# Transformer block: two attention branches, routed mixture of experts, final norm

A Trainium2 kernel in Tile, and a series of changes to it. Each change is traced through the code, then its result is given.

The kernel processes 512 tokens of width 1024: two attention branches are merged through gates, projected into `acc`, and followed by 64 routed experts, six per token, plus a shared expert. Routing writes token and gate pairs into the DRAM tensor `table` with 24 indirect scatters issued from the Pool queue. `UNITS` adds up to 136 units of 32 rows, so the experts run as 34 tiles; for each tile `fetch` gathers rows of `h2d` into one of three `xg` buffers, PE transposes and multiplies them, and `combine` adds the results of tiles 0 to 32 to `acc`. From `order.__enter__()` on, SP issues in program order: it loads expert weights into six slots and copies rows of `table` into `tb`. The framework orders reads and writes of each tile and holds a new tile back until its slot is free, while `follow` adds compile-time edges between chosen instructions.

## The inputs

The reference program's inputs, by name, type and shape:

~~~text
x: float32 [1, 512, 1024]
c: float32 [1, 1024]
positions: int32 [1, 512]
w_mod: float32 [1, 1024, 6144]
b_mod: float32 [1, 6144]
g_mix_norm: float32 [1, 1024]
w_in: float32 [1, 1024, 4008]
b_forget: float32 [1, 8]
g_q_lat: float32 [1, 256]
w_q_up: float32 [1, 256, 768]
g_kv_lat: float32 [1, 128]
w_kv_up: float32 [1, 128, 1024]
w_o_mla: float32 [1, 512, 1024]
w_o_fox: float32 [1, 512, 1024]
w_out: float32 [1, 1024, 1024]
g_ffn_norm: float32 [1, 1024]
w_router: float32 [1, 1024, 64]
b_router: float32 [1, 64]
w_exp_gate: float32 [1, 64, 1024, 256]
w_exp_up: float32 [1, 64, 1024, 256]
w_exp_down: float32 [1, 64, 256, 1024]
w_sh_gate: float32 [1, 1024, 256]
w_sh_up: float32 [1, 1024, 256]
w_sh_down: float32 [1, 256, 1024]
g_final: float32 [1024]
~~~

## The kernel

This version passes the check below. Parts that the changes do not touch are left out, as marked.

~~~python
import math
from contextlib import ExitStack
import numpy as np
import concourse.bass as bass
import concourse.tile as tile
from concourse import mybir
from concourse.bass import ds
F32 = mybir.dt.float32
F32R = mybir.dt.float32r
BF = mybir.dt.bfloat16
I32 = mybir.dt.int32
I16 = mybir.dt.int16
U32 = mybir.dt.uint32
AF = mybir.ActivationFunctionType
ALU = mybir.AluOpType
AX = mybir.AxisListType
PSUM = bass.MemoryType.PSUM
DRAM = bass.MemoryType.DRAM
D = 1024
S = 512
NT = S // 128
KD = D // 128
EPS = 1e-6
NEG = -1e30
MAGIC = 12582912.0
MAN, WB, LASTM = ["DVE", "Pool", "Activation"], 1, 1
WARM = 11, 26, 10
FILL = (3, 3, 4, 2, 2, 1)
SEEDED, LAG = 2, 2
GUB, KS, DLAG = 2, 4, 2
F0 = 24
TG, NB, WIDE, NORD = 2, 1, 256, (0, 1)
SE = 2, 1, 1
PUSH, PUSH2 = (0, 1, 4), (0, 0, 2, 1)
EARLY = 1
SPL = (4, 7)
HOLD = 0
HREST = (1, 2, 3)
FOL = 1
SEQ = (((2, 3), ()), ((3, 3), ["n0"]), ((2, 2), ()), ((3, 2), ["s0", "n1", "r0", "g0"]), ((2, 1), ()),
       ((3, 1), ["s1", "p0", "r1", "g1"]), ((2, 0), ()),
       ((3, 0), ["n2", "n3", "c0", "p1", "s2", "s3", "c1", "r2", "r3", "h0"]))
REST_STEPS = ["g2", "p2", "p3", "c2"], ["g3", "c3"]
SEQ = [(p, [(t[0], int(t[1])) for t in todo]) for p, todo in SEQ]
PW = {0: 3, 1: 3}
CHM, SOC = 0, 1
ENTRY = "e1 g1 u1 f0 s2 s3 d1 f1 e3 g3 s4 u3 s5 s6 s7 s8"
BYACT, HALVES = 1, 2
MODS, GST, MODE = 2, 8, ["vvvvvvvv"] * 4
E0 = 4
UNITS = [3] * E0 + [4] + [3] * 10 + [2] * 41 + [1] * 8
def make_layout():
# ... lines 53 to 57 left out
    for group in (big, mid):
        spread += [((i + 0.5) / len(group), r) for i, r in enumerate(group)]
    ranks = head + [r for _, r in sorted(spread)] + small
    layout, at = [], 0
    for r in ranks:
        pieces, left = [], UNITS[r]
        while left:
            n = min(left, 4 - at % 4)
            pieces.append((at // 4, at % 4, n, UNITS[r] - left))
            at, left = at + n, left - n
        layout.append((r, pieces))
    assert at % 4 == 0
    return layout, at // 4
LAYOUT, TILES = make_layout()
def two_pi_parts():
    rest, parts = 2.0 * math.pi, []
    for _ in range(3):
        e = math.floor(math.log2(rest)) - 7
        q = math.floor(rest / 2.0 ** e) * 2.0 ** e
        parts.append(q)
        rest -= q
    return parts + [rest]
def build(ctx, tc, a, out, dbg=None):
    nc = tc.nc
    V, A, G, PE, SP = nc.vector, nc.scalar, nc.gpsimd, nc.tensor, nc.sync
    f = lambda ap: ap.bitcast(F32)
    def dump(name, ap):
        if dbg is not None and name in dbg:
            SP.dma_start(dbg[name], ap)
    def pool(name, bufs=1, stack=ctx, **kw):
        if kw.get("space") is not DRAM:
            kw["reuse_waits"] = "tile"
        return stack.enter_context(tc.tile_pool(name=name, bufs=bufs, **kw))
    const = pool("const")
    dram = pool("dram", space=DRAM)
    ident = const.tile([128, 128], F32, name="ident")
    G.memset(ident, 1.0)
    G.affine_select(ident, ident, [[1, 128]], ALU.is_equal, 0.0, base=0, channel_multiplier=-1)
    ones = const.tile([128, 128], F32, name="ones")
    G.memset(ones, 1.0)
    mh = const.tile([128, 4], F32, name="mh")
    G.memset(mh, -0.5)
    modd = dram.tile([6 * D], F32, name="modd")
# ... lines 101 to 103 left out
    identb = gp.tile([128, 128], BF, name="identb")
    V.tensor_copy(identb, ident)
    tri = gp.tile([128, 128], BF, name="tri")
    G.memset(tri, 0.0)
    G.affine_select(tri, tri, [[-1, 128]], ALU.is_ge, NEG, base=0, channel_multiplier=1)
    gates = [[gp.tile([128, S], F32, name=f"gate{j}{b}") for b in range(KD)] for j in range(2)]
    p1 = ExitStack()
    hpool = pool("hpool", stack=p1, side="right")
    hH = hpool.tile([128, KD, S], F32R, name="hH")
    hL = hpool.tile([128, KD, S], F32R, name="hL")
    cs = hpool.tile([128, 8, 32], F32, name="cs")
# ... lines 115 to 120 left out
    idle = o_p.tile([128, S], F32, name="idle", tag="oc")
    def warm(n):
        for _ in range(n):
            PE.matmul(idle[:, 0:128], ident, ident, start=True, stop=True)
    warm(WARM[0])
    def mm3(o, l, r, start, stop):
        PE.matmul(o, l[0], r[0], start=start, stop=False)
        PE.matmul(o, l[1], r[0], start=False, stop=False)
        return PE.matmul(o, l[0], r[1], start=False, stop=stop)
    def split(H, L, src, he, le):
        if he is A:
            A.copy(H, src)
        else:
            he.tensor_copy(H, src)
        return le.tensor_tensor(L, src, f(H), ALU.subtract)
# ... lines 136 to 140 left out
    def up_weights():
        wq = wup.tile([128, 2, 8, 96], F32, name="wq")
        SP.dma_start(wq, a["w_q_up"][0].rearrange("(k p) (h c) -> p k h c", p=128, c=96))
        wqH = wup.tile([128, 2, 8, 128], F32R, name="wqH")
        wqL = wup.tile([128, 2, 8, 128], F32R, name="wqL")
# ... lines 146 to 153 left out
        wk = wup.tile([128, 8, 128], F32, name="wk")
        SP.dma_start(wk, a["w_kv_up"][0].rearrange("p (h c) -> p h c", c=128))
        wkH = wup.tile([128, 2, 8, 64], F32R, name="wkH")
        wkL = wup.tile([128, 2, 8, 64], F32R, name="wkL")
# ... lines 158 to 161 left out
    def rope_tables():
        ropec = const.tile([128, 2], F32, name="ropec")
# ... lines 164 to 182 left out
    with ExitStack() as st:
        px = pool("px", 1, stack=st)
        crow = px.tile([128, 8], F32, name="crow")
        SP.dma_start(crow, a["c"].rearrange("o (p k) -> (o p) k", p=128))
        vec = px.tile([24, 128], F32, name="vec", tag="mk", bufs=2)
        SP.dma_start(vec[0:16], a["b_mod"][:, 0:2 * D].rearrange("o (r c) -> (o r) c", c=128))
        SP.dma_start(vec[16:24], a["g_mix_norm"].rearrange("o (r c) -> (o r) c", c=128))
        x = px.tile([128, NT, D], F32, name="x")
        wA = px.tile([128, KD, S], F32, name="wA")
        G.memset(wA[:, :, 456:512], 0.0)
        wG = wpool.tile([128, KD, 256], F32, name="wG", tag="raw")
        def load_k(k):
            w = px.tile([128, 8, 256], F32, name="wm", bufs=3)
# ... lines 196 to 207 left out
        ce = px.tile([128, 8], F32, name="ce")
# ... lines 209 to 213 left out
        sel4 = px.tile([128, 1], F32, name="sel4")
        V.tensor_reduce(sel4, ident[:, 0:128:32], AX.X, ALU.add)
        vps = tr_p.tile([128, S], F32, name="vps", tag="tr")
        PE.transpose(vps[:, 0:24], vec, ident[0:24, 0:24])
        vcol = px.tile([128, 24], F32, name="vcol")
# ... lines 219 to 221 left out
        heads = [mm_p.tile([128, S], F32, name=f"hd{j}", tag="mm") for j in range(3)]
        heads += [s_p.tile([128, S], F32, name=f"hd{j}", tag="s") for j in range(3, 5)]
        heads += [idle]
        ab = px.tile([128, 8, 2], F32, name="ab")
        mks, wks = {}, {}
        def mod_k(k):
            mp = tr_p.tile([128, S], F32, name="mp", tag="tr")
            for r in range(8):
                g = r % 4
                PE.matmul(mp[g * 32:(g + 1) * 32, 0:256], cs[:, r], wm[k][:, r], start=(r < 4), stop=(r >= 4))
            mks[k] = px.tile([128, 256], F32, name="mk", tag="mk", bufs=2)
            (A.copy if k else V.tensor_copy)(mks[k], mp[:, 0:256])
        def shift_k(k):
            mk = mks.pop(k)
            cp = tr_p.tile([128, S], F32, name="cp", tag="tr")
            for j in range(2):
                PE.matmul(cp[:, j:j + 1], mk[:, j * 128:(j + 1) * 128], sel4, start=True, stop=True)
            V.tensor_tensor(ab[:, k, 0:1], cp[:, 0:1], vcol[:, k:k + 1], ALU.add)
            V.tensor_scalar(ab[:, k, 1:2], cp[:, 1:2], vcol[:, 8 + k:9 + k], vcol[:, 16 + k:17 + k],
                            op0=ALU.add, op1=ALU.mult)
        def hidden_k(k):
            if k:
                shift_k(k)
            tp = tr_p.tile([128, S], F32, name="tp", tag="tr")
# ... lines 246 to 249 left out
            h = wpool.tile([128, S], F32, name="h", tag="t2")
            V.tensor_scalar(h, tp, ab[:, k, 1:2], ab[:, k, 0:1], op0=ALU.mult, op1=ALU.add)
            split(hH[:, k], hL[:, k], h, A, V)
        def weights_k(k):
            H = px.tile([128, 768], F32R, name="wkH", bufs=2)
            L = px.tile([128, 768], F32R, name="wkL", tag="wkL", bufs=2)
            split(H[:, 0:512], L[:, 0:512], wA[:, k], A, V)
            split(H[:, 512:768], L[:, 512:768], wG[:, k], A, G)
            wks[k] = H, L
        def heads_k(k, js):
            H, L = wks[k]
            for j in js:
                c = slice(j * 128, (j + 1) * 128)
                mm3(heads[j], (H[:, c], L[:, c]), (hH[:, k], hL[:, k]), k == 0, k == KD - 1)
# ... lines 264 to 269 left out
        ssq = px.tile([128, NT], F32, name="ssq")
        rstd = px.tile([128, NT], F32, name="rstd")
        for i in range(NT):
            sq = px.tile([128, D], BF, name="sq", tag="wkL", bufs=2)
# ... lines 274 to 302 left out
    def w_chunk(c0, n=256):
        w = wpool.tile([128, KD, n], F32, name="w", tag="raw")
        SP.dma_start(w, wiv[:, :, c0:c0 + n])
        return w
    def w_split(src):
        H = wpool.tile([128, KD, 128], F32R, name="wH", tag="wH")
        L = wpool.tile([128, KD, 128], F32R, name="wL", tag="wL")
        split(H, L, src, A, V)
        return H, L
    def proj(W):
        o = mm_p.tile([128, S], F32, name="o", tag="mm")
        for k in range(KD):
            mm3(o, (W[0][:, k], W[1][:, k]), (hH[:, k], hL[:, k]), k == 0, k == KD - 1)
        return o
    def mod_steps():
        def close(q, ms):
            bm = wpool.tile([64, S], F32, name="bm", tag="t2")
            for g in range(2):
                SP.dma_start(bm[g * 32:(g + 1) * 32], bass.AP(
                    tensor=a["b_mod"].tensor, offset=a["b_mod"].offset + q * D + g * 512, ap=[[0, 32], [1, 512]]))
            if q == 4:
                gf = wpool.tile([64, S], F32, name="gf", tag="t2")
                for g in range(2):
                    SP.dma_start(gf[g * 32:(g + 1) * 32], bass.AP(
                        tensor=a["g_ffn_norm"].tensor, offset=a["g_ffn_norm"].offset + g * 512,
                        ap=[[0, 32], [1, 512]]))
            mp = mm_p.tile([128, S], F32, name="mp", tag="mm")
            for g in range(2):
                PE.matmul(mp[g * 32:(g + 1) * 32], ones[:, 0:32], ms[:, g * 512:(g + 1) * 512], start=True, stop=True)
            V.tensor_tensor(bm, mp[0:64], bm, ALU.add)
            if q == 2:
                V.tensor_scalar(bm, bm, 0.5, None, op0=ALU.mult)
            elif q == 4:
                V.scalar_tensor_tensor(bm, bm, 1.0, gf, op0=ALU.add, op1=ALU.mult)
            G.dma_start(modd.rearrange("(q g n) -> q g n", g=2, n=512)[q], bm[0:64:32])
        for q in range(2, 6):
            ms = modp.tile([128, D], F32, name="ms")
            for k in range(8):
                w = modp.tile([128, D], F32, name="w", bufs=3)
# ... lines 342 to 360 left out
    qT = mla.tile([96, 8, S], F32, name="qT")
    kT = mla.tile([96, 8, S], F32, name="kT")
    vm = mla.tile([128, NT, S], F32, name="vm")
    lat = pool("lat", 1, stack=lst)
    def gate_steps(tag):
        for j in range(2):
            for b in range(2 - 2 * j, KD):
                if b % 2 == 0:
                    wg = w_chunk(1960 + j * D + b * 128)
                W = w_split(wg[:, :, b % 2 * 128:b % 2 * 128 + 128])
                o = tag[0].tile([128, S], F32, name="o", tag=tag[1])
# ... lines 372 to 379 left out
    def fill(n):
        for _ in range(n):
            next(gate_iter, None)
    gq = const.tile([128, 2], F32, name="gq")
    SP.dma_start(gq, a["g_q_lat"].rearrange("o (k p) -> p (o k)", p=128))
    V.tensor_scalar(gq, gq, 1.0 / math.sqrt(96.0), None, op0=ALU.mult)
    gkv = const.tile([128, 1], F32, name="gkv")
    SP.dma_start(gkv, a["g_kv_lat"].rearrange("o p -> p o"))
    rf = lat.tile([128, S], F32, name="rf")
    sq = [lat.tile([128, S], F32, name=f"sq{j}") for j in range(3)]
# ... lines 390 to 397 left out
    ssum = tr_p.tile([128, S], F32, name="ssum", tag="tr")
    var = lat.tile([128, 2, 2 * NT], F32, name="var")
# ... lines 400 to 408 left out
    for m, (srcs, gain) in enumerate((([q0, q1], gq), ([kv0], gkv))):
        rs = tr_p.tile([128, S], F32, name="rs", tag="tr")
# ... lines 411 to 413 left out
        rsb = lat.tile([128, S], F32, name=f"rs{m}")
        A.copy(rsb, rs)
        for j, src in enumerate(srcs):
            y = sq[2 * m + j]
            H = lat.tile([128, S], F32R, name=f"nH{m}{j}")
            L = lat.tile([128, S], F32R, name=f"nL{m}{j}")
# ... lines 420 to 424 left out
    kp1 = wpool.tile([32, S], F32, name="kp1", tag="t2")
    kp2 = wpool.tile([32, S], F32, name="kp2", tag="t2")
# ... lines 427 to 431 left out
    def up_q(b):
        o = mm_p.tile([128, S], F32, name="o", tag="mm")
        for k in range(2):
            mm3(o, (wqH[:, k, b], wqL[:, k, b]), normed[k], k == 0, k == 1)
        return o
    for g in range(2):
        oa = up_q(4 + g)
        ob = up_q(6 + g)
        t1 = wpool.tile([128, S], F32, name="t1", tag="t2")
        t2 = wpool.tile([128, S], F32, name="t2", tag="t2")
# ... lines 442 to 447 left out
        for b in range(2 * g, 2 * g + 2):
# ... lines 449 to 451 left out
            o = mm_p.tile([128, S], F32, name="o", tag="mm")
# ... lines 453 to 456 left out
    for i in range(NT):
        o = mm_p.tile([128, S], F32, name="o", tag="mm")
# ... lines 459 to 465 left out
    bf = const.tile([128, 1], F32, name="bf")
    SP.dma_start(bf[64:72], a["b_forget"].rearrange("o h -> h o"))
    fg = lat.tile([128, S], F32, name="fg")
    fe = lat.tile([128, S], F32, name="fe")
# ... lines 470 to 477 left out
    cumF = lat.tile([128, S], F32, name="cumF")
    V.tensor_tensor_scan(cumF[fr], fe[fr], fg[fr], 0.0, ALU.mult, ALU.add)
    cumd = dram.tile([8, 6, S], F32R, name="cumd")
    cums = [lat.tile([128, S], F32R, name=f"cum{j}", tag=f"n{'HL'[j % 2]}0{j // 2}") for j in range(4)]
# ... lines 482 to 493 left out
    omH = omp.tile([128, 4, S], F32R, name="omH")
    omL = omp.tile([128, 4, S], F32R, name="omL")
    def attention(logits, v, oH, oL, att):
        for b in range(4):
            PT = {}
            for h in (2 * b, 2 * b + 1):
                P = []
                for i in range(NT):
                    n = (i + 1) * 128
                    sp = s_p.tile([128, S], F32, name="sp", tag="s")
# ... lines 504 to 506 left out
                    nm = att.tile([128, 3], F32, name="nm", tag="nm", bufs=6)
                    V.tensor_reduce(nm[:, 0:1], sp[:, :n], AX.X, ALU.max, negate=True)
                    p = att.tile([128, n], F32, name="p", tag=f"p{i}", bufs=1 if i == NT - 1 else 2)
# ... lines 510 to 513 left out
                for j in range(NT):
                    tp = tr_p.tile([128, S], F32, name="tp", tag="tr")
# ... lines 516 to 518 left out
                    pt = att.tile([128, m], F32, name="pt", tag=f"pt{j}", bufs=2)
# ... lines 520 to 524 left out
            oc = o_p.tile([128, S], F32, name="oc", tag="oc")
# ... lines 526 to 540 left out
    def mod_fill():
        for _ in range(MODS):
            next(steps, None)
    fst = ExitStack()
    fox = pool("fox", 1, stack=fst)
    qHL, kHH, qHd, kLd = (fox.tile([128, 8, S], F32R, name=n) for n in ("qHL", "kHH", "qHd", "kLd"))
    vf = fox.tile([128, NT, S], F32, name="vf")
# ... lines 548 to 569 left out
    for b in range(4):
# ... lines 571 to 574 left out
        vT = wpool.tile([128, S], F32, name="vT", tag="t2")
        A.copy(vT, o)
        tp = tr_p.tile([128, S], F32, name="tp", tag="tr")
# ... lines 578 to 586 left out
    def push():
        if late:
            late.pop(0)()
    def load_gu(slot, e, parts=1):
        gu = slots[slot][0].tile([128, 2, KD, 256], F32, name="gu", tag=f"gu{slot}")
        for k in range(0, KD, KD // parts):
            for j, src in enumerate((wegv, weuv)):
                v = src[e].rearrange("o (p k) f -> (o p) k f", k=KD)
                SP.dma_start(gu[:, j, k:k + KD // parts], v[:, k:k + KD // parts])
        return gu
    def load_dn(slot, e):
        dn = slots[slot][1].tile([128, 2, D], F32, name="dn", tag=f"dn{slot}")
        SP.dma_start(dn, wedv[e].rearrange("o (p j) n -> (o p) j n", j=2))
        return dn
    def load_expert(slot, e, parts=1, now=True):
        gu = slots[slot][0].tile([128, 2, KD, 256], F32, name="gu", tag=f"gu{slot}")
        dn = slots[slot][1].tile([128, 2, D], F32, name="dn", tag=f"dn{slot}")
# ... lines 604 to 622 left out
    of = slots[1][0].tile([128, 2, 4, S], F32R, name="of", tag="gu1")
# ... lines 624 to 627 left out
    def branch_raw(wo, j, b):
        raw[j, b] = wo.tile([128, 4, 128], F32, name="w", tag="raw")
        SP.dma_start(raw[j, b], wov[j][:, :, b * 128:b * 128 + 128])
    def branch_split(wo, j, b, he=A):
        wH = wo.tile([128, 4, 128], F32R, name="wH", tag="wH")
        wL = wo.tile([128, 4, 128], F32R, name="wL", tag="wL")
        split(wH, wL, raw[j, b], he, G)
        return wH, wL
# ... lines 636 to 639 left out
    first_raw = slots[1][1].tile([128, 4, 4, 128], F32, name="first_raw", tag="dn1")
    shared = load_expert(0, None)
    gfe = wo.tile([128, D], F32, name="gfe", bufs=1)
# ... lines 643 to 649 left out
    def branch(wo, j, b, oH, oL):
        if (j, b) not in raw:
            branch_raw(wo, j, b)
        wH, wL = parts.pop((j, b), None) or branch_split(wo, j, b)
        o = mm_p.tile([128, S], F32, name="o", tag="mm")
        for k in range(4):
            mm3(o, (wH[:, k], wL[:, k]), (oH[:, k], oL[:, k]), k == 0, k == 3)
        V.scalar_tensor_tensor(gates[j][b], gates[j][b], 1.0, o, op0=ALU.add, op1=ALU.mult)
    for b in range(EARLY):
        branch(wo, 0, b, omH, omL)
    def fox_logits(h):
        r = slice(0, 128 if h % 2 else 68)
        return [(qHL[:, h], kHH[:, h]), (qHd[r, h], kLd[r, h])]
# ... lines 663 to 673 left out
    mg = [wpb.tile([128, 2, KD, 256], F32R, name="mg0", tag="gu3")]
    mg = [(mg[0][:, 0], mg[0][:, 1]),
          [wpb.tile([128, KD, 256], F32R, name=f"mg1{t}", tag=t) for t in ("dn4", "dn5")]]
    wraw = wpb.tile([128, KD, 256], F32, name="wraw", tag="dn3")
    def out_raw(c):
        for h in (slice(0, 4), slice(4, 8)):
            SP.dma_start(wraw[:, h], owv[:, h, c * 256:c * 256 + 256])
    def out_split(c):
        w = slots[4 + c % 2][0].tile([128, 2, KD, 256], F32R, name="wo", tag=f"gu{4 + c % 2}")
        for h in (slice(0, 4), slice(4, 8)):
            split(w[:, 0, h], w[:, 1, h], wraw[:, h], A, V)
        return w[:, 0], w[:, 1]
# ... lines 686 to 707 left out
    NE, STRIDE, FAR = 64, 640, 1 << 20
    keep = pool("keep")
    acc = keep.tile([128, NT, D], F32, name="acc")
    gfb = gmb = keep.tile([128, D], F32, name="gmb")
    ab2 = keep.tile([128, 2, KD], F32, name="ab2")
    hs = keep.tile([128, 2, S], F32, name="hs")
    tb = keep.tile([128, TILES + 1, 2], I32, name="tb")
    h2d = dram.tile([S, D], F32, name="h2d")
# ... lines 716 to 718 left out
    h2T = np_.tile([128, KD, S], F32, name="h2T")
    st2 = np_.tile([128, 2, NT], F32, name="st2")
    bc = lambda ap, n=D: bass.AP(tensor=ap.tensor, offset=ap.offset, ap=[[0, 128], [1, n]])
    wr = rt.tile([128, KD, NE], F32, name="wr")
    brow = rt.tile([128, NE], F32, name="brow")
    iota_e = rt.tile([128, NE], F32, name="iota_e")
    G.iota(iota_e, pattern=[[1, NE]], base=0, channel_multiplier=0, allow_small_or_imprecise_dtypes=True)
    low8 = rt.tile([128, 8, 8], I32, name="low8")
    G.memset(low8, 1)
    G.affine_select(low8, low8, [[1, 8], [-1, 8]], ALU.is_gt, 0, base=0, channel_multiplier=0)
    onesb = rt.tile([128, 128], BF, name="onesb")
    G.memset(onesb, 1.0)
    before = rt.tile([128, 128], BF, name="before")
    G.affine_select(before, onesb, [[1, 128]], ALU.is_gt, 0.0, base=0, channel_multiplier=-1)
    ecol = rt.tile([128, 1], F32, name="ecol")
    G.iota(ecol, pattern=[[0, 1]], base=0, channel_multiplier=1, allow_small_or_imprecise_dtypes=True)
    tokid = rt.tile([128, NT], I32, name="tokid")
    G.iota(tokid, pattern=[[128, NT]], base=0, channel_multiplier=1)
    pays = [rt.tile([128, 6, 2], I32, name=f"pay{i}") for i in range(NT)]
    for i in range(NT):
        G.tensor_copy(pays[i][:, :, 0], tokid[:, i:i + 1].to_broadcast([128, 6]))
    pairs = rt.tile([128, NE], F32, name="pairs")
    G.tensor_tensor(pairs, ident[:, 0:NE], ident[:, NE:2 * NE], ALU.add)
    sel = rt.tile([128, NT, NE], BF, name="sel")
    table = dram.tile([NE * STRIDE, 2], I32, name="table")
    empty = rt.tile([128, 64, 2], I32, name="empty", tag="lgT")
# ... lines 745 to 772 left out
    def follow(second, first):
        tc.add_manual_dep(second.ins, first.ins.name, mybir.DependencyInfo(
            mybir.DependencyClass.NoSync, mybir.DependencyReason.DATA), reason="the order on the engine")
    def out_proj(i, c, W):
        t = slice(i % 2 * 128, i % 2 * 128 + 128)
        mH, mL = mg[i // 2]
        n = slice(c * 256, c * 256 + 256)
        o = mm_p.tile([128, S], F32, name="o", tag="mm")
        for k in range(KD):
            last[0] = mm3(o[:, :256], (mH[:, k, t], mL[:, k, t]), (W[0][:, k], W[1][:, k]), k == 0, k == KD - 1)
        tt = np2.tile([128, 256], F32, name="tt")
        V.tensor_tensor(tt, o[:, :256], gmb[:, n], ALU.mult)
        (G if i < 2 else V).tensor_tensor(acc[:, i, n], acc[:, i, n], tt, ALU.add)
    def modulate(eng, out, src, k):
        if eng is A:
            A.activation(out, src, AF.Identity, bias=ab2[:, 1, k:k + 1], scale=ab2[:, 0, k:k + 1])
        else:
            V.tensor_scalar(out, src, ab2[:, 0, k:k + 1], ab2[:, 1, k:k + 1], op0=ALU.mult, op1=ALU.add)
    def norm2(i):
        t = slice(i * 128, (i + 1) * 128)
        h2p = np2.tile([128, KD, 128], F32, name="h2p", bufs=2)
# ... lines 794 to 799 left out
        for g in range(2):
            tp = tr_p.tile([128, S], F32, name="tp", tag="tr")
# ... lines 802 to 805 left out
    r_ = lambda shape, dt, name: rt.tile(shape, dt, name=name)
    scores, picks, places, pows, chosen = {}, {}, {}, {}, []
    def score(i):
        t = slice(i * 128, (i + 1) * 128)
        lg = mm_p.tile([128, S], F32, name="lg", tag="mm")
# ... lines 811 to 813 left out
        lgT = rt.tile([128, 128], F32, name="lgT")
        A.copy(lgT, lg[:, :128])
        lg = mm_p.tile([128, S], F32, name="lg", tag="mm")
        PE.matmul(lg[:, :NE], lgT, pairs, start=True, stop=True)
        sc = rt.tile([128, NE], F32, name="sc", bufs=2)
        A.activation(sc, lg[:, :NE], AF.Exp, scale=-1.0)
        scores[i] = sc
    def route(i):
# ... lines 822 to 841 left out
        chm = rt.tile([128, 8, 8], F32, name="chm")
# ... lines 843 to 849 left out
        ixf = rt.tile([128, 8], F32, name=f"ixf{i}")
        V.tensor_copy(ixf, ix)
        oh = rt.tile([128, 6, NE], BF, name="oh", bufs=2)
# ... lines 853 to 857 left out
    def gates6(i):
        oh, ixf, sc = picks[i]
        ohs = r_([128, 6, NE], F32, "ohs")
        V.tensor_tensor(ohs, oh, sc[:, None, :].to_broadcast([128, 6, NE]), ALU.mult)
        g6 = r_([128, 2, 6], F32, "g6")
        V.tensor_reduce(g6[:, 0], ohs, AX.X, ALU.add)
        gsum = r_([128, 2], F32, "gsum")
        V.tensor_reduce(gsum[:, 0:1], g6[:, 0], AX.X, ALU.add)
        V.reciprocal(gsum[:, 1:2], gsum[:, 0:1])
        pay = pays[i]
        V.tensor_scalar(f(pay[:, :, 1]), g6[:, 0], gsum[:, 1:2], 2.5, op0=ALU.mult, op1=ALU.mult)
    def place(i):
        (oh, ixf, _), pay = picks[i], pays[i]
        pos = mm_p.tile([128, S], F32, name="pos", tag="mm")
# ... lines 872 to 879 left out
        at = rt.tile([128, 6], F32, name=f"at{i}")
        V.tensor_tensor(ohs, oh, pos[:, None, :NE].to_broadcast([128, 6, NE]), ALU.mult)
        V.tensor_reduce(at, ohs, AX.X, ALU.add)
        adr = rt.tile([128, 6], I32, name=f"adr{i}")
# ... lines 884 to 886 left out
    def scatter(i):
        adr, pay = places.pop(i)
        for j in range(6):
            d = G.indirect_dma_start(out=table, out_offset=bass.IndirectOffsetOnAxis(ap=adr[:, j:j + 1], axis=0),
                                     in_=pay[:, j], in_offset=None)
            if i in PW:
                follow(d, pows[PW[i]])
            for e in scat:
                tc.declare_no_dep(d.ins, e.ins, reason="every entry has its own row")
            scat.append(d)
    wsg, wsd = shared
    def shared_in(g, blocks=range(2)):
        t = slice(g * 256, g * 256 + 256)
        for b in blocks:
            og = s_p.tile([128, S], F32, name="og", tag="s")
            ou = s_p.tile([128, S], F32, name="ou", tag="s")
            for j, o in ((0, og), (1, ou)):
                for k in range(KD):
                    m = PE.matmul(o[:, :256], wsg[:, j, k, b * 128:(b + 1) * 128], h2T[:, k, t],
                                  start=(k == 0), stop=(k == KD - 1))
                    if k == 0 and g == 0 and 2 * b + j >= HOLD:
                        follow(m, last[0])
            last[1] = A.activation(hs[:, b, t], og[:, :256], AF.Tanh, scale=0.5)
            V.scalar_tensor_tensor(hs[:, b, t], hs[:, b, t], 1.0, og[:, :256], op0=ALU.add, op1=ALU.mult)
            V.scalar_tensor_tensor(hs[:, b, t], hs[:, b, t], 0.5, ou[:, :256], op0=ALU.mult, op1=ALU.mult)
    def shared_out(blocks):
        for i, n in blocks:
            if 1:
                o = mo_p.tile([128, S], F32, name="so", tag="y")
                for b in range(2):
                    m = PE.matmul(o, hs[:, b, i * 128:(i + 1) * 128], wsd[:, b, n * 512:(n + 1) * 512],
                                  start=(b == 0), stop=(b == 1))
                    follow(m, turned[0])
                c = slice(n * 512, n * 512 + 512)
                V.tensor_tensor(acc[:, i, c], acc[:, i, c], o, ALU.add)
# ... lines 922 to 927 left out
    WT[fixed[2]] = load_expert(3, slice(2, 3))
    def routing(todo):
        for fn, j in todo:
            {"n": norm2, "s": score, "c": scatter, "r": route, "g": gates6, "p": place, "h": lambda j: shared_in(j // 2, [j % 2])}[fn](j)
    for (i, c), todo in SEQ:
        out_proj(i, c, chunks[c])
        routing(todo)
    REST = [[(t[0], int(t[1])) for t in todo] for todo in REST_STEPS]
    SP.dma_start(gfb, bc(modd[5 * D:6 * D]))
    WT[fixed[3]] = load_expert(4, slice(3, 4))
    krow = rt.tile([128, NE], F32, name="krow")
    V.tensor_scalar(krow, iota_e, -1.0, float(NE - 1), op0=ALU.mult, op1=ALU.add)
    V.tensor_scalar(krow[:, 0:E0], krow[:, 0:E0], 1e6, None, op0=ALU.add)
    kcol = rt.tile([128, 1], F32, name="kcol")
    G.tensor_scalar(kcol, ecol, -1.0, float(NE - 1), op0=ALU.mult, op1=ALU.add)
    G.tensor_scalar(kcol[0:E0], kcol[0:E0], 1e6, None, op0=ALU.add)
    cr = mm_p.tile([128, S], F32, name="cr", tag="mm")
    cc = mm_p.tile([128, S], F32, name="cc", tag="mm")
# ... lines 946 to 949 left out
    cnt = rt.tile([NE, 4], F32, name="cnt")
    rowk = rt.tile([128, NE], F32, name="rowk")
# ... lines 952 to 954 left out
    cmpk = rt.tile([NE, NE], F32, name="cmpk")
    V.scalar_tensor_tensor(cmpk, rowk[0:NE], cnt[:, 1:2], ones[0:NE, 0:NE], op0=ALU.is_gt, op1=ALU.mult,
                           accum_out=cnt[:, 2:3])
    ohr = rt.tile([NE, NE], F32, name="ohr")
    V.tensor_scalar(ohr, iota_e[0:NE], cnt[:, 2:3], None, op0=ALU.is_equal)
    pm = mm_p.tile([128, S], F32, name="pm", tag="mm")
    PE.matmul(pm[0:1, :NE], ecol[0:NE], ohr, start=True, stop=True)
    sched = keep.tile([1, 2, NE], I32, name="sched")
    V.tensor_copy(sched[:, 0], pm[0:1, :NE])
    V.tensor_scalar(sched[:, 1], pm[0:1, :NE], float(STRIDE), None, op0=ALU.mult)
    routing(REST[0])
    first_pieces = [(rank, u, n, r) for rank, pieces in LAYOUT for T, u, n, r in pieces if T == 0]
    holds = np2.tile([128, 8, 128], F32, name="h2p", bufs=2)
    steps = holds[:, NT]
# ... lines 969 to 975 left out
    for j, (rank, u, n, r) in enumerate(first_pieces):
        if rank < E0:
            who.append(float(rank))
        else:
            ep = mm_p.tile([128, S], F32, name="ep", tag="mm")
            PE.matmul(ep[:, 0:1], ecol[0:NE].to_broadcast([NE, 128]), ohr[:, rank:rank + 1], start=True, stop=True)
            who.append(small[:, 8 + j:9 + j])
            V.tensor_copy(who[-1], ep[:, 0:1])
        for i, (ixf, at, pay) in enumerate(chosen):
# ... lines 985 to 992 left out
    tk = mm_p.tile([128, S], F32, name="tk", tag="mm")
# ... lines 994 to 996 left out
    routing(REST[1])
    def first_gates():
        gt = mm_p.tile([128, S], F32, name="gt", tag="mm")
        for j, (rank, u, n, r) in enumerate(first_pieces):
            for i, (ixf, at, pay) in enumerate(chosen):
                gc = small[:, 32 + j * NT + i:33 + j * NT + i]
                V.scalar_tensor_tensor(small[:, 104:110], ixf[:, 0:6], who[j], f(pay[:, :, 1]), op0=ALU.is_equal,
                                       op1=ALU.mult, accum_out=gc)
                for v in range(u, u + n):
                    PE.matmul(gt[v * 32:v * 32 + 32, 0:1], holds[:, i, v * 32:v * 32 + 32], gc, start=(i == 0),
                              stop=(i == NT - 1))
        V.tensor_copy(f(tb[:, 0, 1:2]), gt[:, 0:1])
    ovr = rt.tile([NE, 8], F32, name="ovr")
    ov2 = rt.tile([NE, 2, NE], F32, name="ov2")
# ... lines 1011 to 1017 left out
    V.tensor_scalar(ov2[:, 0, 0:4], iota_e[0:NE, 0:4], 128.0, None, op0=ALU.mult)
    V.scalar_tensor_tensor(ov2[:, 1, 0:4], ov2[:, 0, 0:4], ovr[:, 1:2], ones[0:NE, 0:4], op0=ALU.is_lt,
                           op1=ALU.mult, accum_out=ovr[:, 2:3])
    nbb = rt.tile([NE, 1], BF, name="nbb")
    V.tensor_copy(nbb, ovr[:, 2:3])
    ob = mm_p.tile([128, S], F32, name="ob", tag="mm")
# ... lines 1024 to 1032 left out
    om = mm_p.tile([128, S], F32, name="om", tag="mm")
    PE.matmul(om[0:1, 0:NE], ecol[0:NE], ov2[:, 0], start=True, stop=True)
    om2 = mm_p.tile([128, S], F32, name="om2", tag="mm")
    PE.matmul(om2[0:1, 0:NE], ones[0:NE, 0:1], ov2[:, 1], start=True, stop=True)
    om3 = mm_p.tile([128, S], F32, name="om3", tag="mm")
    PE.matmul(om3[0:1, 0:1], ones[0:NE, 0:1], ovr[:, 2:3], start=True, stop=True)
    over = keep.tile([1, 2, NE], I32, name="over")
    nover = keep.tile([1, 1], I32, name="nover")
# ... lines 1041 to 1048 left out
    dump("sched", sched)
    if dbg and "table" in dbg:
        SP.dma_start(dbg["table"], table)
    nst.close()
    ps.close()
    work = pool("work")
    mo_p = pool("mo_p", 2, space=PSUM)
    for name, w, dt, n in (("yH", D, F32R, 2), ("yL", D, F32R, 2), ("oht", S, F32R, 2), ("ys", S, F32, 1),
                           ("iota_t", S, I16, 1), ("hid", 256, F32, 1), ("hT", 256, F32, 1), ("tokf", 1, F32, 6),
                           ("xT", D, F32, 1)):
        work.tile([128, w], dt, name=name, bufs=n)
    xg = [work.tile([128, D], F32, name=f"xg{j}") for j in (1, 0)][::-1] + [hs.rearrange("p b t -> p (b t)")]
    for j in range(2):
        m = A.mul(xg[j].rearrange("p (k t) -> p k t", t=128), ones[:, None, :].to_broadcast([128, KD, 128]), 0.0)
        if j == 0:
            follow(last[1], m)
    iota_t = work.tile([128, S], I16, name="iota_t")
    where, free, entry = dict(zip(fixed, (2, 1, 3, 4))), [5, 0], {}
    order = tc.manual_schedule(engines={mybir.EngineType.SP})
    order.__enter__()
    def load_slots(q):
        rank, pieces = LAYOUT[q]
        if all(T == 0 for T, *_ in pieces):
            return
        o = rank * STRIDE if rank < E0 else SP.value_load(sched[0:1, 1, rank:rank + 1], min_val=0,
                                                          max_val=(NE - 1) * STRIDE)
        for T, u, n, r in pieces:
            if T == 0:
                continue
            src = table[o + r * 32:o + (r + n) * 32] if rank < E0 else table[ds(o + r * 32, n * 32)]
            SP.dma_start(tb[u * 32:(u + n) * 32, T], src)
    tail = [q for q, (_, pieces) in enumerate(LAYOUT) if pieces[-1][0] == TILES - 1]
    def get_expert(q):
        if q not in WT:
            rank = LAYOUT[q][0]
            e = ds(SP.value_load(sched[0:1, 0, rank:rank + 1], min_val=0, max_val=NE - 1), 1)
            where[q] = free.pop(0)
            WT[q] = [load_gu(where[q], e, 2 if q == NE - 1 else 1), None]
            late.append((q, e))
            while len(late) > DLAG and late[0][0] not in tail:
                next_dn()
        return WT[q]
    def next_dn():
        q, e = late.pop(0)
        WT[q][1] = load_dn(where[q], e)
    def fetch(T, x):
        last[0] = G.indirect_dma_start(out=x, out_offset=None, in_=h2d,
                             in_offset=bass.IndirectOffsetOnAxis(ap=tb[:, T, 0:1], axis=0),
                             bounds_check=S - 1, oob_is_err=False)
        tokf = work.tile([128, 1], F32, name="tokf", bufs=6)
        follow(G.tensor_copy(tokf, tb[:, T, 0:1]), last[0])
        return tokf
    turned = [None]
    def turn(x, xT, parts=range(2)):
        for g in parts:
            tp = mo_p.tile([128, S], F32, name="tp", tag="tr")
            for k in range(4):
                turned[0] = PE.transpose(tp[:, k * 128:(k + 1) * 128], x[:, (g * 4 + k) * 128:(g * 4 + k + 1) * 128],
                                         ident)
            for k in range(4):
                modulate(V if g else A, xT[:, g * 4 + k], tp[:, k * 128:(k + 1) * 128], g * 4 + k)
    def new_xT():
        return work.tile([128, KD, 128], F32, name="xT")
    def first(groups, xT, ks=range(KD), gu=None):
        if gu is None:
            gu = mo_p.tile([128, S], F32, name="gu", tag="gu", bufs=GUB)
        for part in groups:
            for k in ks:
                for lo, n, (w, _) in part:
                    last[0] = PE.matmul(gu[lo:lo + n], xT[:, k, lo:lo + n], w[:, :, k], start=(k == 0),
                                        stop=(k == KD - 1))
        return gu,
    def hide(gu):
        hid = work.tile([128, 256], F32, name="hid")
        A.activation(hid, gu[:, 0:256], AF.Silu)
        V.tensor_tensor(hid, hid, gu[:, 256:512], ALU.mult)
        return hid
    def turn_hidden(hid):
        tp = mo_p.tile([128, S], F32, name="tp", tag="ht", bufs=1)
        hv = hid.rearrange("p (f j) -> p j f", j=2)
        for j in range(2):
            PE.transpose(tp[:, j * 128:(j + 1) * 128], hv[:, j], ident)
        hT = work.tile([128, 2, 128], F32, name="hT")
        A.copy(hT, tp[:, 0:256].rearrange("p (j t) -> p j t", j=2))
        return hT
    def spread(tokf):
        oht = work.tile([128, S], F32R, name="oht", bufs=2)
        V.tensor_scalar(oht, iota_t, tokf, None, op0=ALU.is_equal)
        yH = work.tile([128, D], F32R, name="yH", bufs=2)
        yL = work.tile([128, D], F32R, name="yL", bufs=2)
        return oht, yH, yL
    def expert_out(n, T, ents, hT, state, wide=512):
        _, yH, yL = state
        c = slice(n * 512, n * 512 + 512)
        y = mo_p.tile([128, S], F32, name="y", tag="y")
        for j in range(2):
            for lo, m, (_, w) in ents:
                last[0] = PE.matmul(y[lo:lo + m], hT[:, j, lo:lo + m], w[:, j, c], start=(j == 0), stop=(j == 1))
        ys = work.tile([128, S], F32, name="ys")
        blocks = [slice(b, b + wide) for b in range(0, 512, wide)]
        for b in blocks:
            V.scalar_tensor_tensor(ys[:, b], y[:, b], f(tb[:, T, 1:2]), gfb[:, c][:, b], op0=ALU.mult, op1=ALU.mult)
        return [split(yH[:, c][:, b], yL[:, c][:, b], ys[:, b], A, V) for b in blocks]
    def tile_work(T, ents, xT, tokf, middle=(), hidden=None):
        hid = hidden or hide(*first([ents], xT))
        for fn in middle[:1]:
            fn()
        hT = turn_hidden(hid)
        for fn in middle[1:2]:
            fn()
        while any(w[1] is None for _, _, w in ents):
            next_dn()
        state = spread(tokf)
        for n in range(2):
            expert_out(n, T, ents, hT, state)
            for fn in middle[2 + n:3 + n]:
                fn()
        return state
    def combine(state, rows=range(NT), tags=(("cb", 1), ("y", 2), ("y", 2)), cols=(slice(0, 512), slice(512, 1024))):
        at = 0
        for c in cols:
            for i in rows:
                tag, bufs = tags[at % len(tags)]
                at += 1
                o = mo_p.tile([128, S], F32, name="o", tag=tag, bufs=bufs)
                for q, (oht, yH, yL) in enumerate(state):
                    m = PE.matmul(o, oht[:, i * 128:(i + 1) * 128], yH[:, c], start=(q == 0), stop=False)
                    PE.matmul(o, oht[:, i * 128:(i + 1) * 128], yL[:, c], start=False, stop=(q == len(state) - 1))
                d = V.tensor_tensor(acc[:, i, c], acc[:, i, c], o, ALU.add)
        return m, d
    AHEAD, seen = 9, set()
    def tile_ents(T):
        ents, more = [], []
        for q, (rank, pieces) in enumerate(LAYOUT):
            for t, u, n, r in pieces:
                if t == T:
                    if q not in seen:
                        seen.add(q)
                        if q:
                            free.append(where[q - 1])
                        more.append(q + AHEAD)
                    w = get_expert(q)
                    while n:
                        m = 2 if u % 2 == 0 and n >= 2 else 1
                        ents.append((u * 32, m * 32, w))
                        u, n = u + m, n - m
        for q in more:
            if q < NE:
                load_slots(q)
# ... lines 1198 to 1200 left out
    for step, q in ((t[0], int(t[1])) for t in ENTRY.split()):
        if step == "s":
            load_slots(q)
        elif step == "f":
            toks[q] = fetch(q, xg[q])
            if q == 0 and F0 < len(scat):
                follow(scat[F0], last[0])
        elif step == "e":
            where[q], rank = free.pop(0), LAYOUT[q][0]
            e = ds(SP.value_load(sched[0:1, 0, rank:rank + 1], min_val=0, max_val=NE - 1), 1)
            gu = slots[where[q]][0].tile([128, 2, KD, 256], F32, name="gu", tag=f"gu{where[q]}")
# ... lines 1212 to 1217 left out
        elif step == "d":
            WT[q][1] = load_dn(where[q], entry[q][1])
    late.append((3, entry[3][1]))
    follow(G.iota(iota_t, pattern=[[1, S]], base=0, channel_multiplier=0), last[0])
    def turn_next(T, parts):
        if parts[0] == 0:
            todo[T] = tile_ents(T), new_xT()
        turn(xg[T % 3], todo[T][1], parts)
        if parts[-1] == 1 and T + 3 < TILES:
            toks[T + 3] = fetch(T + 3, xg[T % 3])
    todo = {}
    full = []
    halves = [slice(0, 512), slice(512, 1024)]
    gfin = xg[(TILES - 3) % 3]
    blocks = [(i, n) for i in range(NT) for n in range(2)]
    turn_next(0, (0, 1))
    shared_out(blocks[:SOC])
    hidden = hide(*first([todo[0][0]], todo[0][1]))
    shared_out(blocks[SOC:])
    toks[2] = fetch(2, xg[2])
    turn_next(1, (0, 1))
    for T in range(TILES - 1):
        ents, xT = todo.pop(T)
        pair = []
        if T % 2 == 0:
            pair, full = full, []
        ahead, more = T + 1 < TILES - 1, T + 2 < TILES
        if ahead:
            gu, = first([todo[T + 1][0]], todo[T + 1][1], range(KS))
        box = []
        def rest():
            if ahead:
                first([todo[T + 1][0]], todo[T + 1][1], range(KS, KD), gu)
                box.append(hide(gu))
            if more:
                turn_next(T + 2, (0,))
            if pair:
                combine(pair)
        middle = lambda: None, rest, lambda: more and turn_next(T + 2, (1,))
        full.append(tile_work(T, ents, xT, toks.pop(T), middle, hidden=hidden))
        hidden = box.pop() if box else None
        if T == TILES - 4:
            SP.dma_start(gfin[0:1], a["g_final"].rearrange("(o n) -> o n", o=1))
            for c in halves:
                o = mo_p.tile([128, S], F32, name="gfo", tag="y")
                PE.matmul(o, ones[0:1, 0:128], gfin[0:1, c], start=True, stop=True)
                A.copy(gfin[:, c], o)
    combine(full)
    T = TILES - 1
    ents, xT = todo.pop(T)
    late_dn = []
    for q, e in late:
        WT[q][1] = slots[where[q]][1].tile([128, 2, D], F32, name="dn", tag=f"dn{where[q]}")
        late_dn.append((WT[q][1], wedv[e].rearrange("o (p j) n -> (o p) j n", j=2)))
    for c in halves:
        for to, src in late_dn:
            SP.dma_start(to[:, :, c], src[:, :, c])
    order.__exit__(None, None, None)
    fs = work.tile([128, 2, NT], F32, name="fs")
    outr = out[0].rearrange("(i p) d -> p i d", p=128)
    groups = [ents[i:i + TG] for i in range(0, len(ents), TG)]
    hid = hide(*first(groups, xT))
    sums = []
    def seed(n):
        for _ in range(n):
            i = len(sums)
            tag, bufs = (("tr", 2), ("tr", 2), ("cb", 1), ("gu", GUB))[i]
            sums.append(mo_p.tile([128, S], F32, name="fo", tag=tag, bufs=bufs))
            follow(PE.matmul(sums[i], ident, acc[:, i, halves[1]], start=True, stop=False), last[0])
    seed(SE[0])
    hT = turn_hidden(hid)
    state = spread(toks.pop(T))
    seed(SE[1])
    expert_out(0, T, ents, hT, state, WIDE)
    seed(SE[2])
    outs = [xg[T % 3], xg[(T - 1) % 3]]
    outs += [work.tile([128, D], F32, name="yo", tag=tag, bufs=n) for tag, n in (("xT", 1), ("yH", 2))]
    def square(i, n, src):
        return A.activation(outs[i][:, halves[n]], src, AF.Square, scale=1.0 / 32.0, accum_out=fs[:, n, i:i + 1])
# ... lines 1297 to 1323 left out
    def finish_more(state):
        ys = [xg[(TILES - 1) % 3], xg[(TILES - 2) % 3]]
        ys += [work.tile([128, D], F32, name="yo", tag=tag, bufs=n) for tag, n in (("xT", 1), ("yH", 2))]
        def scale(i):
            A.activation(ys[i], acc[:, i], AF.Square, accum_out=fs[:, 0, i:i + 1])
            G.tensor_scalar(fs[:, 0, i:i + 1], fs[:, 0, i:i + 1], 1.0 / D, EPS, op0=ALU.mult, op1=ALU.add)
            G.tensor_tensor(fs[:, 1, i:i + 1], fs[:, 0, i:i + 1], mh[:, 0:1], ALU.pow)
        def store(i):
            V.scalar_tensor_tensor(ys[i], acc[:, i], fs[:, 1, i:i + 1], gfin, op0=ALU.mult, op1=ALU.mult)
            SP.dma_start(outr[:, i], ys[i])
# ... lines 1334 to 1350 left out
_INS = ['x', 'c', 'positions', 'w_mod', 'b_mod', 'g_mix_norm', 'w_in', 'b_forget', 'g_q_lat', 'w_q_up', 'g_kv_lat',
        'w_kv_up', 'w_o_mla', 'w_o_fox', 'w_out', 'g_ffn_norm', 'w_router', 'b_router', 'w_exp_gate', 'w_exp_up',
        'w_exp_down', 'w_sh_gate', 'w_sh_up', 'w_sh_down', 'g_final']
def shape_constants():
    inv = np.power(np.float32(10000.0), -np.arange(16, dtype=np.float32) / np.float32(16)).astype(np.float32)
    r = np.arange(128)
    rope = np.stack([inv[r % 16], np.where(r % 32 < 16, -1.0, 1.0)], axis=1).astype(np.float32)
    return {"rope_c": rope}
def make(arrays, dbg=None):
# ... lines 1360 to 1362 left out
    for name, v in arrays.items():
        args[name] = nc.dram_tensor(f"in_{name}_dram", v.shape, mybir.dt.from_np(v.dtype), kind="ExternalInput").ap()
    out = nc.dram_tensor("out_0_dram", (1, S, D), F32, kind="ExternalOutput").ap()
    dbg = {k: nc.dram_tensor(f"dbg_{k}", s, d, kind="ExternalOutput").ap() for k, (s, d) in (dbg or {}).items()}
# ... lines 1367 to 1370 left out
def kernel(**inputs):
    from concourse.bass_utils import run_bass_kernel_spmd as _run
    arrays = {n: np.ascontiguousarray(inputs[n]) for n in _INS}
    arrays.update(shape_constants())
    nc = make(arrays)
    r = _run(nc, [{f"in_{n}_dram": v for n, v in arrays.items()}], core_ids=[0])
    return r.results[0]["out_0_dram"]
~~~

## The check

Each version is built for the chip and then run in the instruction-level simulator with its race detector on. The run must end, and the outputs must be finite and agree with the reference within bounds. A version can fail by a data race (a PSUM bank conflict among them), a semaphore race, a deadlock, NaN or inf, wrong values, a read of memory that it has not written, or a refusal by the build. The simulator fills memory that was never written with NaN and refuses most reads of bytes that still belong to an earlier tile. Tile gives a tile its slot at its first write; tiles of one tag take their slots in the order in which the code first writes them, while other ready work may be reordered; a deadlock over slots is found when the kernel is built.

## Change 1, to the kernel above

~~~diff
--- before.py
+++ after.py
@@ -1053,28 +1053,19 @@
     ps.close()
     work = pool("work")
     mo_p = pool("mo_p", 2, space=PSUM)
-    for name, w, dt, n in (("yH", D, F32R, 2), ("yL", D, F32R, 2), ("oht", S, F32R, 2), ("ys", S, F32, 1),
-                           ("iota_t", S, I16, 1), ("hid", 256, F32, 1), ("hT", 256, F32, 1), ("tokf", 1, F32, 6),
-                           ("xT", D, F32, 1)):
-        work.tile([128, w], dt, name=name, bufs=n)
-    xg = [work.tile([128, D], F32, name=f"xg{j}") for j in (1, 0)][::-1] + [hs.rearrange("p b t -> p (b t)")]
+    xg = [work.tile([128, D], F32, name=f"xg{j}") for j in range(2)] + [hs.rearrange("p b t -> p (b t)")]
     for j in range(2):
-        m = A.mul(xg[j].rearrange("p (k t) -> p k t", t=128), ones[:, None, :].to_broadcast([128, KD, 128]), 0.0)
-        if j == 0:
-            follow(last[1], m)
+        G.memset(xg[j], 0.0)
     iota_t = work.tile([128, S], I16, name="iota_t")
+    G.iota(iota_t, pattern=[[1, S]], base=0, channel_multiplier=0)
     where, free, entry = dict(zip(fixed, (2, 1, 3, 4))), [5, 0], {}
     order = tc.manual_schedule(engines={mybir.EngineType.SP})
     order.__enter__()
     def load_slots(q):
         rank, pieces = LAYOUT[q]
-        if all(T == 0 for T, *_ in pieces):
-            return
         o = rank * STRIDE if rank < E0 else SP.value_load(sched[0:1, 1, rank:rank + 1], min_val=0,
                                                           max_val=(NE - 1) * STRIDE)
         for T, u, n, r in pieces:
-            if T == 0:
-                continue
             src = table[o + r * 32:o + (r + n) * 32] if rank < E0 else table[ds(o + r * 32, n * 32)]
             SP.dma_start(tb[u * 32:(u + n) * 32, T], src)
     tail = [q for q, (_, pieces) in enumerate(LAYOUT) if pieces[-1][0] == TILES - 1]
@@ -1092,7 +1083,7 @@
         q, e = late.pop(0)
         WT[q][1] = load_dn(where[q], e)
     def fetch(T, x):
-        last[0] = G.indirect_dma_start(out=x, out_offset=None, in_=h2d,
+        G.indirect_dma_start(out=x, out_offset=None, in_=h2d,
                              in_offset=bass.IndirectOffsetOnAxis(ap=tb[:, T, 0:1], axis=0),
                              bounds_check=S - 1, oob_is_err=False)
         tokf = work.tile([128, 1], F32, name="tokf", bufs=6)
~~~

The change drops the placeholder `work` tiles, zeroes `xg` with `G.memset`, adds an early `G.iota`, lets `load_slots` handle tile 0, and stops `fetch` from updating `last[0]`. Two things are to be checked: whether every `follow` that uses `last[0]` still gives a legal, acyclic edge, and whether `tb[:, 0]` and both zeroed `xg` tiles hold the right contents when the gathers run.

`last[0]` is now stored by `out_proj`, `first` and `expert_out`, each time a PE matmul. At `f0`, `f1`, the later `G.iota` and `fetch(3, ...)` in `turn_next(0, (0, 1))` it holds the closing matmul of the last `out_proj`, pair (3, 0) of `SEQ`; `fetch(2, ...)`, the fetches traced after it and `seed` find one from `first` or `expert_out`. All were traced before the instruction that follows them, `F0 < len(scat)` is 24 < 24, and the backward edge `follow(last[1], m)` is gone, so no circle can close. The two `G.iota` writes store the same values.

Entry 0 is a fixed expert of 3 units. Entry 1 is never given to `load_slots`, which gets 2 to 8 and `q + 9`, so, since the kernel above passes, it fits the one unit left of tile 0. Entries from 2 on start at unit 4 or later, and `tb[:, 0]` keeps the values from `tk` and `first_gates`.

Both memsets write `xg[j]` ahead of its gather, and write-after-write tracking keeps that order; rows that this gather skips by `bounds_check=S - 1` stay 0.0. The dropped placeholders were never written, and later calls state `bufs` of 2 or 6 themselves.

Verdict: it passes the check.

Result: the version passed the check.

## Change 2, to the kernel above

~~~diff
--- before.py
+++ after.py
@@ -44,7 +44,7 @@
 SEQ = [(p, [(t[0], int(t[1])) for t in todo]) for p, todo in SEQ]
 PW = {0: 3, 1: 3}
 CHM, SOC = 0, 1
-ENTRY = "e1 g1 u1 f0 s2 s3 d1 f1 e3 g3 s4 u3 s5 s6 s7 s8"
+ENTRY = "e1 g1 u1 f0 s2 s3 d1 f1 s4 e3 g3 u3"
 BYACT, HALVES = 1, 2
 MODS, GST, MODE = 2, 8, ["vvvvvvvv"] * 4
 E0 = 4
~~~

The change shortens `ENTRY`, dropping steps `s5` to `s8` and placing `s4` before `e3 g3 u3`. Two things are to be checked: whether the rows of `tb` for every `LAYOUT` entry, 5 to 8 included, are loaded by some `load_slots` call before a `fetch` or `expert_out` reads them, and whether the weight loads of entry 3 keep their slots and data in the new SP order.

`load_slots` is called from two places. The `ENTRY` loop now names 2, 3 and 4. `tile_ents` names `q + AHEAD` with `AHEAD` 9, so its first value is 0 + 9 = 9. Entries 5, 6, 7 and 8 fall between the two. Entry 0 has 3 units and each later one at least 1, so entry 5 starts at unit 7 or beyond, outside tile 0, and the `tk` and `first_gates` writes to `tb[:, 0]` cannot stand in for its rows.

For entry 3, `free` starts as `[5, 0]`; `e1` pops 5 and `e3` pops 0 in either string. `s4` ahead of `e3` reads `table` and takes no slot. `gu0` is handed over once the shared weights have been read, so these weights are in order.

All 34 tiles are fetched: 0 and 1 in `ENTRY`, 2 after `shared_out`, the rest by `turn_next`. Each gather reads all 128 rows of `tb[:, T, 0:1]`. The tile that holds entry 5 has rows in `tb` that were never written, and the gather takes its token indices from those bytes.

Verdict: it reads memory that it has not written, or goes out of bounds.

Result: the version read memory that it had not written, or went out of bounds.

~~~text
RuntimeError: Attempt to read data for sbuf tensor tb_3452 (id: 496) accessed memory that's potentially conflicting with
  - gate13_89 (line 109, 
~~~

## Change 3, to the kernel above

~~~diff
--- before.py
+++ after.py
@@ -1068,13 +1068,9 @@
     order.__enter__()
     def load_slots(q):
         rank, pieces = LAYOUT[q]
-        if all(T == 0 for T, *_ in pieces):
-            return
         o = rank * STRIDE if rank < E0 else SP.value_load(sched[0:1, 1, rank:rank + 1], min_val=0,
                                                           max_val=(NE - 1) * STRIDE)
         for T, u, n, r in pieces:
-            if T == 0:
-                continue
             src = table[o + r * 32:o + (r + n) * 32] if rank < E0 else table[ds(o + r * 32, n * 32)]
             SP.dma_start(tb[u * 32:(u + n) * 32, T], src)
     tail = [q for q, (_, pieces) in enumerate(LAYOUT) if pieces[-1][0] == TILES - 1]
@@ -1092,7 +1088,7 @@
         q, e = late.pop(0)
         WT[q][1] = load_dn(where[q], e)
     def fetch(T, x):
-        last[0] = G.indirect_dma_start(out=x, out_offset=None, in_=h2d,
+        G.indirect_dma_start(out=x, out_offset=None, in_=h2d,
                              in_offset=bass.IndirectOffsetOnAxis(ap=tb[:, T, 0:1], axis=0),
                              bounds_check=S - 1, oob_is_err=False)
         tokf = work.tile([128, 1], F32, name="tokf", bufs=6)
~~~

The change removes the two tile-0 tests from `load_slots` and stops `fetch` from storing its gather in `last[0]`. Two things are to be checked: whether the instruction then held in `last[0]` is a valid predecessor for the `tokf` copies and the `iota_t` write, and whether `tb[:, 0]` keeps the entries that the `tk` result and `first_gates` put there.

At `f0`, `last[0]` now holds the final matmul stored by `out_proj`, the one of pair (3, 0) in `SEQ`, and `f1`, the `iota_t` write and `fetch(3, ...)` in `turn_next(0, (0, 1))` find the same one. From `fetch(2, xg[2])` on it holds a matmul stored by `first` or `expert_out`. Each of these was traced before the copy that follows it, and the one backward edge printed, `follow(last[1], m)`, starts from an `m` traced before every such copy, so the new edges cannot form a circle. `follow(scat[F0], last[0])` stays unreached, since 24 < 24 is false. The copy still waits for its rows of `tb` as an ordinary read after a write, and no data passes between gather and copy.

There is no `e0`, and `free` is empty after `e1` and `e3`, so `get_expert(0)` must find entry 0 among the fixed experts, whose `UNITS` are 3. Entry 1 appears in no `s` step and lies below the first `q + AHEAD`, 9, so, since the kernel above passes, its rows all lie in tile 0: exactly the fourth unit. Entries from 2 on begin at unit 4 or beyond. The removed tests never applied to a called entry, and `tb[:, 0]` keeps both its columns.

Verdict: it passes the check.

Result: the version passed the check.

## Change 4, to the kernel above

~~~diff
--- before.py
+++ after.py
@@ -994,7 +994,6 @@
     for i in range(NT)[::-1]:
         PE.matmul(tk[:, 0:1], holds[:, i], tokv[:, i:i + 1], start=(i == NT - 1), stop=(i == 0))
     V.tensor_scalar(tb[:, 0, 0:1], tk[:, 0:1], float(FAR), None, op0=ALU.add)
-    routing(REST[1])
     def first_gates():
         gt = mm_p.tile([128, S], F32, name="gt", tag="mm")
         for j, (rank, u, n, r) in enumerate(first_pieces):
~~~

The change deletes the call `routing(REST[1])`, which runs steps `g3` and `c3`, that is `gates6(3)` and `scatter(3)`. Two things are to be checked: whether the gate column of `pays[3]` is written before `first_gates` reads it, and whether `table` receives the rows of the last 128 tokens before `load_slots` reads it.

`pays[3]` has two columns. `G.tensor_copy(pays[i][:, :, 0], ...)` fills column 0 with token numbers. Column 1 is written by `V.tensor_scalar(f(pay[:, :, 1]), ...)` in `gates6(i)`. `SEQ` runs `g0` and `g1`, `REST[0]` runs `g2`, and `g3` stands only in `REST[1]`, whose call is deleted. `first_gates` walks all of `chosen` up to `stop=(i == NT - 1)`, so i = 3 is included, and its `V.scalar_tensor_tensor` reads `f(pay[:, :, 1])` as a tensor input. For i = 3 those six words per partition were never written through this tile; they are bytes that an earlier owner of the memory left.

The second place is a fault too. `scatter(3)` no longer sends the entries of tokens 384 to 511, so 18 scatters remain and `table` lacks those rows when `load_slots` copies from it. That only alters values, which are compared after the run ends.

The unwritten read is met first, while the gates of tile 0 are being formed for `tb[:, 0, 1:2]`, before any output exists.

Verdict: it reads memory that it has not written, or goes out of bounds.

Result: the version read memory that it had not written, or went out of bounds.

~~~text
RuntimeError: Attempt to read data for sbuf tensor pay3_3480 (id: 510) accessed memory that's potentially conflicting with
  - omL_1047 (line 495, 
~~~

## Change 5, to the kernel above

~~~diff
--- before.py
+++ after.py
@@ -44,7 +44,7 @@
 SEQ = [(p, [(t[0], int(t[1])) for t in todo]) for p, todo in SEQ]
 PW = {0: 3, 1: 3}
 CHM, SOC = 0, 1
-ENTRY = "e1 g1 u1 f0 s2 s3 d1 f1 e3 g3 s4 u3 s5 s6 s7 s8"
+ENTRY = "e1 g1 u1 f0 s2 d1 s3 f1 s4 s5 s6 s7 s8 e3 g3 u3"
 BYACT, HALVES = 1, 2
 MODS, GST, MODE = 2, 8, ["vvvvvvvv"] * 4
 E0 = 4
~~~

The change reorders `ENTRY`: `d1` moves ahead of `s3`, and `s4` to `s8` all come before `e3 g3 u3`. Two things are to be checked: whether all rows of `tb` that `fetch` reads at `f1` are loaded by steps issued before it, and whether the SP queue, with entry 3's weight loads last, reaches every load without a circular wait.

In the kernel above only `s2` and `s3` stand ahead of `f1`, and that gather reads all 128 rows of `tb[:, 1, 0:1]`; since that kernel passes, entries 2 and 3 supply the whole of tile 1. In the new string `s2` and `s3` both still precede `f1`, with `d1` between them. The framework makes the gather wait for both copies. `s4` to `s8` remain ahead of `fetch(2, xg[2])`, which is traced after the loop.

On SP, `d1` waits for the tag `dn5`, earlier held by `mg1dn5`, which `out_proj` reads for i = 2 and 3; those matmuls use nothing that `ENTRY` loads. `s3` to `s8` take no slot and wait for the 24 scatters, whose inputs come from the routing steps traced earlier. `e3` still pops 0, because `e1` popped 5 first, and `gu0` is freed by the `shared_in` matmuls, which read `h2T` and the shared weights. None of these waits points to a later SP instruction. Entry 3 is first multiplied in tile 1 or later, after `u3` in program order, so its load is tracked and awaited.

Verdict: it passes the check.

Result: the version passed the check.
